# A change to a kernel

A Trainium2 kernel in Tile. Each change is traced through the code before it is run; then its result is given, and at the end why.

## The inputs

From the reference program:

~~~python
D_MODEL = 2048
BATCH = 1
SEQ = 512
DEPTH = 1
N_MIXERS = 3
PLE_DIM = 256
D_FF = 4 * D_MODEL
CHUNK = 64
EPS = 1e-6
GLA_HEADS = 4
GLA_DK = D_MODEL // 2 // GLA_HEADS
GLA_DV = D_MODEL // GLA_HEADS
GLA_GATE_RANK = 16
GLA_GATE_NORM = 16.0
HGRN_EXPAND = 128
HGRN_HEADS = D_MODEL // HGRN_EXPAND
HGRN_DK = HGRN_EXPAND
HGRN_DV = D_MODEL // HGRN_HEADS
SSM_EXPAND = 2
SSM_DINNER = SSM_EXPAND * D_MODEL
SSM_HEADDIM = 64
SSM_HEADS = SSM_DINNER // SSM_HEADDIM
SSM_GROUPS = 8
SSM_STATE = 128
SSM_CONV = 4
SSM_CONV_DIM = SSM_DINNER + 2 * SSM_GROUPS * SSM_STATE
N_GLA = len(range(0, DEPTH, N_MIXERS))
N_HGRN = len(range(1, DEPTH, N_MIXERS))
N_SSM = len(range(2, DEPTH, N_MIXERS))
kernel_name = 'hybrid_gla_hgrn2_mamba2_trunk'
~~~

The reference program's inputs, by name, type and shape:

~~~text
x: float32 [1, 512, 2048]
p: float32 [1, 1, 512, 256]
norm_mix: float32 [1, 2048]
norm_mlp: float32 [1, 2048]
norm_ple: float32 [1, 2048]
norm_final: float32 [2048]
w_up: float32 [1, 2048, 8192]
w_down: float32 [1, 8192, 2048]
w_ple_proj: float32 [1, 256, 2048]
w_ple_gate: float32 [1, 2048, 2048]
gla_w_in: float32 [1, 2048, 6160]
gla_w_gk2: float32 [1, 16, 1024]
gla_b_gk: float32 [1, 1024]
gla_gn: float32 [1, 512]
gla_w_out: float32 [1, 2048, 2048]
hgrn_lb_logits: float32 [1, 2048]
hgrn_w_in: float32 [0, 2048, 8192]
hgrn_gn: float32 [0, 128]
hgrn_w_out: float32 [0, 2048, 2048]
ssm_w_in: float32 [0, 2048, 10304]
ssm_conv_w: float32 [0, 4, 6144]
ssm_conv_b: float32 [0, 6144]
ssm_dt_bias: float32 [0, 64]
ssm_a_log: float32 [0, 64]
ssm_d: float32 [0, 64]
ssm_norm: float32 [0, 4096]
ssm_w_out: float32 [0, 4096, 2048]
~~~

## The kernel

This version passes the check below.

~~~python
from contextlib import ExitStack
import numpy as np
import concourse.bass as bass
import concourse.tile as tile
from concourse import mybir
from concourse._compat import with_exitstack
F32 = mybir.dt.float32
F32R = mybir.dt.float32r
U8 = mybir.dt.uint8
I32 = mybir.dt.int32
AF = mybir.ActivationFunctionType
ALU = mybir.AluOpType
P = 128
T = 512
D = 2048
DFF = 8192
NK = D // P
NTT = T // P
H = 4
DK = 256
DV = 512
RANK = 16
PLE = 256
EPS = 1e-6
HALVES = (64, 32, 16, 8, 4, 2, 1)
FFC = 1024
NFK = FFC // P
_INS = [
    "x", "p", "norm_mix", "norm_mlp", "norm_ple", "norm_final", "w_up", "w_down",
    "w_ple_proj", "w_ple_gate", "gla_w_in", "gla_w_gk2", "gla_b_gk", "gla_gn", "gla_w_out",
]
def shape_constants():
    ident = np.eye(P, dtype=np.float32)
    restart = np.ones((P, T), np.float32)
    restart[:, ::P] = 0.0
    s = np.arange(P)[:, None]
    c = np.arange(64)[None, :]
    masks = []
    for h in HALVES:
        lo = 2 * h * (c // h)
        m = ((s >= lo) & (s < lo + h)).astype(np.float32)
        masks.append(np.tile(m, (1, NTT)))
    masks.append(np.tile(np.eye(P, dtype=np.float32), (1, NTT)))
    return ident, restart, np.ascontiguousarray(np.concatenate(masks, axis=1))
@with_exitstack
def trunk_kernel(ctx, tc, a, out):
    nc = tc.nc
    const = ctx.enter_context(tc.tile_pool(name="const", bufs=1))
    wpool = ctx.enter_context(tc.tile_pool(name="wpool", bufs=4))
    spool = ctx.enter_context(tc.tile_pool(name="spool", bufs=34))
    small = ctx.enter_context(tc.tile_pool(name="small", bufs=8))
    mm = ctx.enter_context(tc.tile_pool(name="mm", bufs=6, space=bass.MemoryType.PSUM))
    at = ctx.enter_context(tc.tile_pool(name="at", bufs=2, space=bass.MemoryType.PSUM))
    dram = ctx.enter_context(tc.tile_pool(name="dram", bufs=1, space=bass.MemoryType.DRAM))
    def slot(shape, name, dtype=F32):
        return spool.tile(shape, dtype, tag="s", name=name)
    def tiny(shape, name):
        return small.tile(shape, F32, tag="tiny", name=name)
    def bank(name):
        return mm.tile([P, 512], F32, tag="mm", name=name)
    def abank(name):
        return at.tile([P, 512], F32, tag="at", name=name)
    ident = const.tile([P, P], F32, name="ident")
    nc.sync.dma_start(ident, a["c_ident"])
    ones = const.tile([P, P], F32, name="ones")
    nc.vector.memset(ones, 1.0)
    VOFF = {}
    vcols = const.tile([P, 64], F32, name="vcols")
    off = 0
    for n in ("norm_mix", "norm_mlp", "norm_ple", "gla_b_gk", "gla_gn"):
        VOFF[n] = off
        off += a[n].shape[1] // P
    vrows = [const.tile([n, P], F32, name=f"vrows{b}") for b, n in enumerate((16, off - 16))]
    for n in VOFF:
        k = a[n].shape[1] // P
        eng, dst = (nc.scalar, vrows[0]) if n == "norm_mix" else (nc.gpsimd, vrows[1][VOFF[n] - 16:VOFF[n] - 16 + k, :])
        eng.dma_start(dst, a[n].rearrange("o (k p) -> (o k) p", p=P))
    def vec_columns(b):
        n, o = ((16, 0), (off - 16, 16))[b]
        ps = bank(f"ps_vec{b}")
        nc.tensor.transpose(out=ps[:, :n], in_=vrows[b], identity=ident[:n, :n])
        nc.vector.tensor_copy(vcols[:, o:o + n], ps[:, :n])
    def vec(n, k):
        return vcols[:, VOFF[n] + k:VOFF[n] + k + 1]
    restart = const.tile([P, T], F32, name="restart")
    masks = const.tile([P, 256 * len(HALVES) + T], U8, name="masks")
    att_diag = const.tile([P, T], F32, name="att_diag")
    xT_d = dram.tile([NK, P, T], F32, name="xT_d")
    gated_d = dram.tile([NK, P, T], F32, name="gated_d")
    def load_w(src, shape, name):
        raw = wpool.tile(shape, F32, tag="raw", name=f"raw_{name}", bufs=3)
        nc.sync.dma_start(raw, src)
        hi = wpool.tile(shape, F32R, tag="whi", name=f"whi_{name}")
        nc.scalar.copy(hi, raw)
        lo = wpool.tile(shape, F32R, tag="wlo", name=f"wlo_{name}")
        nc.vector.tensor_tensor(out=lo, in0=raw, in1=hi.bitcast(F32), op=ALU.subtract)
        return hi, lo
    def w_rows(w, k0, nk, c0, nc_):
        return w[k0 * P:(k0 + nk) * P, c0:c0 + nc_].rearrange("(k p) c -> p k c", p=P)
    def mm3(ps, wa, wb, first, last):
        nc.tensor.matmul(ps, lhsT=wa[0], rhs=wb[0], start=first, stop=False)
        nc.tensor.matmul(ps, lhsT=wa[0], rhs=wb[1], start=False, stop=False)
        nc.tensor.matmul(ps, lhsT=wa[1], rhs=wb[0], start=False, stop=last)
    def hl(t):
        return t[:, 0, :], t[:, 1, :]
    def step(bg):
        if bg is not None:
            next(bg, None)
    def proj_a(w, k0, xs, c0, ncols, evac, bg=None, name="pa"):
        n = len(xs)
        for g in range(ncols // 256):
            pss = [bank(f"ps_{name}{g}_{i}") for i in range(2)]
            for k4 in range(n // 4):
                hi, lo = load_w(w_rows(w, k0 + 4 * k4, 4, c0 + 256 * g, 256), [P, 4, 256], f"{name}{g}_{k4}")
                for kk in range(4):
                    k = 4 * k4 + kk
                    for i in range(2):
                        s = slice(i * P, (i + 1) * P)
                        mm3(pss[i], (hi[:, kk, s], lo[:, kk, s]), hl(xs[k]), k == 0, k == n - 1)
                step(bg)
            for i in range(2):
                evac(2 * g + i, pss[i])
    def proj_b(w, xs, c0, evac, bg=None, name="pb"):
        n = len(xs)
        pss = [bank(f"ps_{name}_{t}") for t in range(NTT)]
        for k2 in range(n // 2):
            hi, lo = load_w(w_rows(w, 2 * k2, 2, c0, 512), [P, 2, 512], f"{name}_{k2}")
            for kk in range(2):
                k = 2 * k2 + kk
                for t in range(NTT):
                    s = slice(t * P, (t + 1) * P)
                    xh, xl = hl(xs[k])
                    mm3(pss[t], (xh[:, s], xl[:, s]), (hi[:, kk, :], lo[:, kk, :]), k == 0, k == n - 1)
            step(bg)
        for t in range(NTT):
            evac(t, pss[t])
    def rstd_of(ssum, n, w, name):
        ms = tiny([P, w], f"ms_{name}")
        nc.vector.tensor_scalar(out=ms, in0=ssum, scalar1=1.0 / n, scalar2=EPS, op0=ALU.mult, op1=ALU.add)
        hb = small.tile([P, w], I32, tag="tiny", name=f"hb_{name}")
        nc.vector.tensor_single_scalar(hb, ms.bitcast(I32), 1, op=ALU.arith_shift_right)
        y = tiny([P, w], f"y0_{name}")
        nc.vector.tensor_scalar(
            out=y.bitcast(I32), in0=hb, scalar1=-1.0, scalar2=float(0x5F3759DF), op0=ALU.mult, op1=ALU.add)
        for i in range(3):
            u = tiny([P, w], f"u{i}_{name}")
            nc.vector.tensor_tensor(out=u, in0=y, in1=y, op=ALU.mult)
            nc.vector.scalar_tensor_tensor(out=u, in0=ms, scalar=-0.5, in1=u, op0=ALU.mult, op1=ALU.mult)
            y2 = tiny([P, w], f"y{i + 1}_{name}")
            nc.vector.scalar_tensor_tensor(out=y2, in0=u, scalar=1.5, in1=y, op0=ALU.add, op1=ALU.mult)
            y = y2
        return y
    def token_sums(sq, name):
        ps = abank(f"ps_ts_{name}")
        for t in range(NTT):
            nc.tensor.matmul(ps[:, t:t + 1], lhsT=sq[:, t * P:(t + 1) * P], rhs=ones[:, :1], start=True, stop=True)
        return ps[:, :NTT]
    def bcast(r, dst, name):
        dg = slot([P, NTT, P], f"dg_{name}")
        nc.vector.tensor_tensor(
            out=dg, in0=ident.unsqueeze(1).broadcast_to([P, NTT, P]),
            in1=r.unsqueeze(2).broadcast_to([P, NTT, P]), op=ALU.mult)
        ps = abank(f"ps_bc_{name}")
        nc.tensor.matmul(ps, lhsT=ones, rhs=dg.rearrange("p a b -> p (a b)"), start=True, stop=True)
        nc.scalar.copy(dst, ps)
    x2 = a["x"].rearrange("o t d -> (o t) d")
    w_in = a["gla_w_in"].rearrange("o k c -> (o k) c")
    rb = const.tile([P, T], F32, name="rb")
    rtok = const.tile([P, NTT], F32, name="rtok")
    ssq = const.tile([P, 8, NTT], F32, name="ssq")
    X = [None] * NK
    def load(shape, name):
        return wpool.tile(shape, F32, tag="ld", name=name, bufs=3)
    xc = [None] * (NK // 2)
    def x_load(cc):
        xc[cc] = load([P, NTT, 256], f"x_{cc}")
        nc.sync.dma_start(xc[cc], x2[:, cc * 256:(cc + 1) * 256].rearrange("(j p) c -> p j c", p=P))
    def x_tile(k):
        ps = abank(f"ps_xT{k}")
        for j in range(NTT):
            nc.tensor.transpose(
                out=ps[:, j * P:(j + 1) * P], in_=xc[k // 2][:, j, (k % 2) * P:(k % 2 + 1) * P], identity=ident)
        if k == 0:
            vec_columns(0)
        xt = slot([P, 2, T], f"X_{k}", F32R)
        nc.scalar.activation(out=xt[:, 0, :], in_=ps, func=AF.Copy, scale=vec("norm_mix", k))
        nc.vector.scalar_tensor_tensor(
            out=xt[:, 1, :], in0=ps, scalar=vec("norm_mix", k), in1=xt[:, 0, :].bitcast(F32),
            op0=ALU.mult, op1=ALU.subtract)
        X[k] = xt
        raw = slot([P, T], f"xr_{k}")
        nc.vector.tensor_copy(raw, ps)
        nc.gpsimd.dma_start(xT_d[k], raw)
    def x_squares(cc):
        junk = slot([P, NTT, 256], f"xsq_{cc}")
        for j in range(NTT):
            nc.scalar.activation(
                out=junk[:, j, :], in_=xc[cc][:, j, :], func=AF.Square, accum_out=ssq[:, cc, j:j + 1])
    q = [None] * H
    k_ = [None] * H
    v = [None] * H
    og = [None] * H
    c_ = [None] * H
    def evac_q(h):
        q[h] = slot([P, 2, T], f"q_{h}")
        def f(i, ps):
            nc.vector.scalar_tensor_tensor(
                out=q[h][:, i, :], in0=ps, scalar=DK ** -0.5, in1=rb, op0=ALU.mult, op1=ALU.mult)
        return f
    def evac_k(h):
        k_[h] = slot([P, 2, T], f"k_{h}")
        def f(i, ps):
            nc.vector.tensor_tensor(out=k_[h][:, i, :], in0=ps, in1=rb, op=ALU.mult)
        return f
    ps_lr = bank("ps_lr")
    pss = [bank(f"ps_qk0_{i}") for i in range(4)]
    wqk = [None] * (NK // 4)
    def qk_weights(k4):
        wqk[k4] = [
            load_w(w_rows(w_in, 4 * k4, 4, 1024 * b, 256), [P, 4, 256], f"qk0_{b}_{k4}") for b in range(2)]
    def low_rank(k):
        wt = ws[k // 8][:, k % 8, :]
        if k:
            nc.tensor.matmul(ps_lr[:96, :], lhsT=wt[:, :96], rhs=X[k][:, 1, :], start=False, stop=False)
        nc.tensor.matmul(ps_lr, lhsT=wt, rhs=X[k][:, 0, :], start=k == 0, stop=k == NK - 1)
        if not k:
            nc.tensor.matmul(ps_lr[:96, :], lhsT=wt[:, :96], rhs=X[k][:, 1, :], start=False, stop=False)
    x_load(0)
    x_tile(0)
    qk_weights(0)
    x_tile(1)
    x_load(1)
    x_squares(0)
    ready = 2
    for k in range(NK):
        if k % 4 == 2 and k < NK - 2:
            qk_weights(k // 4 + 1)
        for i in range(4):
            hi, lo = wqk[k // 4][i // 2]
            s = slice((i % 2) * P, (i % 2 + 1) * P)
            mm3(pss[i], (hi[:, k % 4, s], lo[:, k % 4, s]), hl(X[k]), k == 0, k == NK - 1)
        if k == 0:
            vec_columns(1)
            lr_raw = slot([P, NK, RANK], "lr_raw")
            nc.gpsimd.dma_start(lr_raw, w_in[:, 6144:6160].rearrange("(k p) c -> p k c", p=P))
            ws = []
            for b in range(2):
                t = slot([P, NK // 2, P], f"lr_w{b}", F32R)
                nc.vector.memset(t.bitcast(F32), 0.0)
                nc.vector.tensor_copy(t, t.bitcast(F32))
                src = lr_raw[:, b * 8:(b + 1) * 8, :]
                for o in (0, 32, 64):
                    nc.scalar.copy(t[:, :, o:o + RANK], src)
                nc.vector.tensor_tensor(out=t[:, :, 96:96 + RANK], in0=src, in1=t[:, :, 0:RANK].bitcast(F32), op=ALU.subtract)
                ws.append(t)
        if k > 1:
            low_rank(k - 2)
        for _ in range(2):
            if ready < NK:
                if ready % 2 == 0 and ready // 2 + 1 < NK // 2:
                    x_load(ready // 2 + 1)
                x_tile(ready)
                if ready % 2:
                    x_squares(ready // 2)
                ready += 1
        if k == 2:
            w2_raw = slot([P, 1024], "w2_raw")
            nc.gpsimd.memset(w2_raw, 0.0)
            for b in (0, 32, 64, 96):
                nc.gpsimd.dma_start(w2_raw[b:b + RANK, :], a["gla_w_gk2"].rearrange("o r c -> (o r) c"))
            W2 = slot([P, 1024], "W2", F32R)
            nc.scalar.copy(W2, w2_raw)
            nc.vector.tensor_tensor(out=W2[64:96, :], in0=w2_raw[64:96, :], in1=W2[64:96, :].bitcast(F32), op=ALU.subtract)
            nc.gpsimd.dma_start(restart, a["c_restart"])
            nc.gpsimd.memset(att_diag, 0.0)
            nm = a["c_masks"].shape[1]
            for o in range(0, nm, 1024):
                w = min(1024, nm - o)
                mf = slot([P, w], f"mask_f{o}")
                nc.gpsimd.dma_start(mf, a["c_masks"][:, o:o + w])
                nc.gpsimd.tensor_copy(masks[:, o:o + w], mf)
        if k == NK - 4:
            ssum = tiny([P, NTT], "ssum_x")
            nc.vector.tensor_reduce(out=ssum, in_=ssq.rearrange("p c j -> p j c"), axis=mybir.AxisListType.X, op=ALU.add)
            r = rstd_of(ssum, D, NTT, "x")
            nc.vector.tensor_copy(rtok, r)
            bcast(rtok, rb, "x")
    low_rank(NK - 2)
    low_rank(NK - 1)
    fq, fk = evac_q(0), evac_k(0)
    lrs = slot([P, T], "lrs")
    nc.vector.tensor_tensor(out=lrs, in0=ps_lr, in1=rb, op=ALU.mult)
    L = slot([P, T], "L", F32R)
    nc.scalar.copy(L, lrs)
    nc.vector.tensor_tensor(out=L[32:64, :], in0=lrs[32:64, :], in1=L[32:64, :].bitcast(F32), op=ALU.subtract)
    for i in range(2):
        fq(i, pss[i])
    for i in range(2):
        fk(i, pss[2 + i])
    def decay(h):
        yield
        av = slot([P, 2, T], f"za_{h}")
        mn = slot([P, 2, T], f"zm_{h}")
        for d in range(2):
            f = 2 * h + d
            ps = bank(f"ps_z{h}_{d}")
            nc.tensor.matmul(ps, lhsT=W2[:, f * P:(f + 1) * P], rhs=L, start=True, stop=True)
            nc.scalar.activation(out=av[:, d, :], in_=ps, func=AF.Abs, bias=vec("gla_b_gk", f))
            nc.vector.tensor_scalar(
                out=mn[:, d, :], in0=ps, scalar1=vec("gla_b_gk", f), scalar2=0.0, op0=ALU.add, op1=ALU.min)
        yield
        nc.scalar.activation(out=av, in_=av, func=AF.Exp, scale=-1.0)
        nc.scalar.activation(out=av, in_=av, func=AF.Ln, bias=1.0)
        nc.vector.tensor_tensor(out=mn, in0=mn, in1=av, op=ALU.subtract)
        yield
        c_[h] = slot([P, 2, T], f"c_{h}")
        for d in range(2):
            nc.vector.tensor_tensor_scan(
                out=c_[h][:, d, :], data0=restart, data1=mn[:, d, :], initial=0.0, op0=ALU.mult, op1=ALU.add)
        yield
    def pair(t, hh):
        return t.rearrange("p d (b two h) -> p (d b) two h", two=2, h=hh)
    AH = [None] * 3
    yield_ = None
    def scores(h):
        c, qq, kk = c_[h], q[h], k_[h]
        psl = [None] * 4
        made = []
        def make(i):
            hh = HALVES[i]
            nb = 2 * T // (2 * hh)
            e = slot([P, 2, T], f"e_{h}_{i}")
            cv, ev = pair(c, hh), pair(e, hh)
            ref = cv[:, :, 0, hh - 1:hh].broadcast_to([P, nb, hh])
            nc.vector.tensor_tensor(out=ev[:, :, 0, :], in0=ref, in1=cv[:, :, 0, :], op=ALU.subtract)
            nc.vector.tensor_tensor(out=ev[:, :, 1, :], in0=cv[:, :, 1, :], in1=ref, op=ALU.subtract)
            nc.scalar.activation(out=e, in_=e, func=AF.Exp, scale=1.0 / 16)
            qt = slot([P, 2, T // 2], f"qt_{h}_{i}")
            nc.vector.tensor_tensor(
                out=qt.rearrange("p d (b h) -> p (d b) h", h=hh), in0=pair(qq, hh)[:, :, 1, :], in1=ev[:, :, 1, :],
                op=ALU.mult)
            nc.vector.tensor_tensor(out=e, in0=kk, in1=e, op=ALU.mult)
            return qt, e
        def use(i, qt, kt):
            if i % 2 == 0:
                psl[i // 2] = abank(f"ps_l_{h}_{i}")
            o = (i % 2) * 256
            for j in range(NTT):
                for d in range(2):
                    nc.tensor.matmul(
                        psl[i // 2][:, o + j * 64:o + (j + 1) * 64], lhsT=kt[:, d, j * P:(j + 1) * P],
                        rhs=qt[:, d, j * 64:(j + 1) * 64], start=d == 0, stop=d == 1)
        def put(i):
            hh = HALVES[i]
            o = (i % 2) * 256
            nc.vector.copy_predicated(
                out=att_diag.rearrange("p (b two h) -> p b two h", two=2, h=hh)[:, :, 1, :],
                mask=masks[:, i * 256:(i + 1) * 256].rearrange("p (b h) -> p b h", h=hh),
                data=psl[i // 2][:, o:o + 256].rearrange("p (b h) -> p b h", h=hh))
        n = len(HALVES)
        for i in range(n):
            made.append(make(i))
            yield
            if i:
                use(i - 1, *made[i - 1])
            if i % 2 == 0 and i:
                yield
                put(i - 2)
                put(i - 1)
        pr = slot([P, 2, T], f"pr_{h}")
        nc.vector.tensor_tensor(out=pr, in0=qq, in1=kk, op=ALU.mult)
        yield
        use(n - 1, *made[n - 1])
        for j in range(NTT):
            for d in range(2):
                nc.tensor.matmul(
                    psl[3][:, 256 + j:257 + j], lhsT=pr[:, d, j * P:(j + 1) * P], rhs=ones[:, :1],
                    start=d == 0, stop=d == 1)
        eq = slot([P, 2, T], f"eq_{h}")
        nc.scalar.activation(out=eq, in_=c, func=AF.Exp, scale=1.0 / 16)
        ek = slot([P, 2, T], f"ek_{h}")
        c3 = c.rearrange("p d (j t) -> p (d j) t", t=P)
        nc.vector.tensor_tensor(
            out=ek.rearrange("p d (j t) -> p (d j) t", t=P), in0=c3[:, :, P - 1:P].broadcast_to([P, 8, P]), in1=c3,
            op=ALU.subtract)
        nc.scalar.activation(out=ek, in_=ek, func=AF.Exp, scale=1.0 / 16)
        etot = tiny([P, 2, NTT], f"etot_{h}")
        nc.vector.tensor_copy(etot, eq.rearrange("p d (j t) -> p d j t", t=P)[:, :, :, P - 1])
        yield
        put(n - 1)
        nc.vector.copy_predicated(
            out=att_diag.rearrange("p (j t) -> p j t", t=P),
            mask=masks[:, 256 * n:256 * n + T].rearrange("p (j t) -> p j t", t=P),
            data=psl[3][:, 256:260].unsqueeze(2).broadcast_to([P, NTT, P]))
        nc.vector.tensor_tensor(out=eq, in0=qq, in1=eq, op=ALU.mult)
        nc.vector.tensor_tensor(out=ek, in0=kk, in1=ek, op=ALU.mult)
        yield
        pa, pb = abank(f"ps_off0_{h}"), abank(f"ps_off1_{h}")
        def off(dst, sj, t0, nt):
            for d in range(2):
                nc.tensor.matmul(
                    dst, lhsT=ek[:, d, sj * P:(sj + 1) * P], rhs=eq[:, d, t0 * P:(t0 + nt) * P],
                    start=d == 0, stop=d == 1)
        off(pa[:, 0:128], 0, 1, 1)
        off(pa[:, 384:512], 2, 3, 1)
        for d in range(2):
            nc.vector.tensor_scalar_mul(eq[:, d, 3 * P:], eq[:, d, 3 * P:], etot[:, d, 2:3])
            nc.vector.tensor_scalar_mul(ek[:, d, :P], ek[:, d, :P], etot[:, d, 1:2])
        yield
        off(pa[:, 128:384], 0, 2, 2)
        off(pb[:, 0:256], 1, 2, 2)
        yield
        parts = (
            (0, ((att_diag[:, 0:128], 0), (pa[:, 0:384], 128))),
            (1, ((att_diag[:, 128:256], 0), (pb[:, 0:256], 128))),
            (2, ((att_diag[:, 256:384], 0), (pa[:, 384:512], 128))),
        )
        for j, srcs in parts:
            AH[j] = slot([P, 2, T - j * P], f"AH_{h}_{j}", F32R)
            for s, o in srcs:
                w = s.shape[1]
                nc.scalar.copy(AH[j][:, 0, o:o + w], s)
                nc.vector.tensor_tensor(
                    out=AH[j][:, 1, o:o + w], in0=s, in1=AH[j][:, 0, o:o + w].bitcast(F32), op=ALU.subtract)
        yield
    G = [None] * H
    def evac_v(h):
        v[h] = [None] * NTT
        def f(t, ps):
            r = rtok[:, t:t + 1]
            if t == NTT - 1:
                vt = slot([P, DV], f"v_{h}_{t}")
                nc.scalar.activation(out=vt, in_=ps, func=AF.Copy, scale=r)
            else:
                vt = slot([P, 2, DV], f"v_{h}_{t}", F32R)
                nc.scalar.activation(out=vt[:, 0, :], in_=ps, func=AF.Copy, scale=r)
                nc.vector.scalar_tensor_tensor(
                    out=vt[:, 1, :], in0=ps, scalar=r, in1=vt[:, 0, :].bitcast(F32), op0=ALU.mult, op1=ALU.subtract)
            v[h][t] = vt
        return f
    def evac_og(h):
        G[h] = [slot([P, 2, T], f"og_{h}_{b}") for b in range(2)]
        def f(i, ps):
            g = G[h][i // 2]
            nc.vector.tensor_tensor(out=g[:, i % 2, :], in0=ps, in1=rb, op=ALU.mult)
            if i % 2:
                sg = slot([P, 2, T], f"sg_{h}_{i // 2}")
                nc.scalar.activation(out=sg, in_=g, func=AF.Sigmoid)
                for b in range(2):
                    nc.vector.scalar_tensor_tensor(
                        out=g[:, b, :], in0=sg[:, b, :], scalar=vec("gla_gn", i - 1 + b), in1=g[:, b, :],
                        op0=ALU.mult, op1=ALU.mult)
        return f
    GH = [None] * NK
    def load_gated(i):
        raw = load([P, T], f"gr_{i}")
        nc.gpsimd.dma_start(raw, gated_d[i])
        split_gated(i, raw)
    def split_gated(i, src):
        t = slot([P, 2, T], f"GH_{i}", F32R)
        nc.scalar.copy(t[:, 0, :], src)
        nc.vector.tensor_tensor(out=t[:, 1, :], in0=src, in1=t[:, 0, :].bitcast(F32), op=ALU.subtract)
        GH[i] = t
    def outputs(h):
        acc = slot([P, T], f"oacc_{h}")
        ys = [slot([P, 2, T], f"y_{h}_{b}") for b in range(2)]
        for i in range(4):
            ps = bank(f"ps_o{h}_{i}")
            s = slice(i * P, (i + 1) * P)
            for j in range(3):
                mm3(ps[:, j * P:], (v[h][j][:, 0, s], v[h][j][:, 1, s]), hl(AH[j]), j == 0, False)
            nc.tensor.matmul(ps[:, 3 * P:], lhsT=v[h][3][:, s], rhs=att_diag[:, 3 * P:], start=False, stop=True)
            if i == 0:
                nc.scalar.activation(out=acc, in_=ps, func=AF.Square)
            else:
                sq = slot([P, T], f"osq_{h}_{i}")
                nc.scalar.activation(out=sq, in_=ps, func=AF.Square)
                nc.vector.tensor_tensor(out=acc, in0=acc, in1=sq, op=ALU.add)
            nc.vector.tensor_tensor(out=ys[i // 2][:, i % 2, :], in0=ps, in1=G[h][i // 2][:, i % 2, :], op=ALU.mult)
            yield
        r = rstd_of(token_sums(acc, f"o{h}"), DV, NTT, f"o{h}")
        yield
        ro = slot([P, T], f"ro_{h}")
        bcast(r, ro, f"o{h}")
        yield
        for i in range(4):
            y = ys[i // 2][:, i % 2, :]
            nc.vector.tensor_tensor(out=y, in0=y, in1=ro, op=ALU.mult)
            if h < H - 1:
                nc.gpsimd.dma_start(gated_d[4 * h + i], y)
            else:
                split_gated(4 * h + i, y)
        yield
    def chain(*gens):
        for g in gens:
            if g is not None:
                yield from g
    def drain(g):
        for _ in g:
            pass
    for h in range(H):
        if h:
            bg = chain(outputs(h - 1), decay(h))
            proj_a(w_in, 0, X, 256 * h, 256, evac_q(h), bg, f"q{h}_")
            proj_a(w_in, 0, X, 1024 + 256 * h, 256, evac_k(h), bg, f"k{h}_")
            drain(bg)
            bg = scores(h)
        else:
            bg = chain(decay(h), scores(h))
        proj_b(w_in, X, 2048 + 512 * h, evac_v(h), bg, f"v{h}")
        proj_a(w_in, 0, X, 4096 + 512 * h, 512, evac_og(h), bg, f"og{h}_")
        drain(bg)
    bg = outputs(H - 1)
    for i in range(12):
        load_gated(i)
    drain(bg)
    h1 = [slot([P, 2, T], f"h_{i}") for i in range(NK // 2)]
    def h_of(i):
        return h1[i // 2][:, i % 2, :]
    U = [None] * NK
    acc2 = const.tile([P, T], F32, name="acc2")
    def gain_split(i, norm, first):
        t = slot([P, 2, T], f"U_{norm}_{i}", F32R)
        nc.scalar.activation(out=t[:, 0, :], in_=h_of(i), func=AF.Copy, scale=vec(norm, i))
        nc.vector.scalar_tensor_tensor(
            out=t[:, 1, :], in0=h_of(i), scalar=vec(norm, i), in1=t[:, 0, :].bitcast(F32),
            op0=ALU.mult, op1=ALU.subtract)
        U[i] = t
        if first:
            nc.scalar.activation(out=acc2, in_=h_of(i), func=AF.Square)
        else:
            sq = slot([P, T], f"sq_{norm}_{i}")
            nc.scalar.activation(out=sq, in_=h_of(i), func=AF.Square)
            nc.vector.tensor_tensor(out=acc2, in0=acc2, in1=sq, op=ALU.add)
    def evac_out(i, ps):
        xr = load([P, T], f"xres_{i}")
        nc.gpsimd.dma_start(xr, xT_d[i])
        nc.vector.tensor_tensor(out=h_of(i), in0=ps, in1=xr, op=ALU.add)
        gain_split(i, "norm_mlp", i == 0)
    w_out = a["gla_w_out"].rearrange("o k c -> (o k) c")
    proj_a(w_out, 0, GH, 0, D, evac_out, None, "wo")
    r2 = const.tile([P, T], F32, name="r2")
    bcast(rstd_of(token_sums(acc2, "mlp"), D, NTT, "mlp"), r2, "mlp")
    w_up = a["w_up"].rearrange("o k c -> (o k) c")
    w_dn = a["w_down"].rearrange("o k c -> (o k) c")
    UM = U
    U = [None] * NK
    for c in range(DFF // FFC):
        S = [None] * NFK
        def evac_up(i, ps):
            z = slot([P, T], f"z_{c}_{i}")
            nc.vector.scalar_tensor_tensor(out=z, in0=ps, scalar=0.0, in1=r2, op0=ALU.max, op1=ALU.mult)
            nc.scalar.activation(out=z, in_=z, func=AF.Square)
            t = slot([P, 2, T], f"S_{c}_{i}", F32R)
            nc.scalar.copy(t[:, 0, :], z)
            nc.vector.tensor_tensor(out=t[:, 1, :], in0=z, in1=t[:, 0, :].bitcast(F32), op=ALU.subtract)
            S[i] = t
        proj_a(w_up, 0, UM, FFC * c, FFC, evac_up, None, f"up{c}_")
        def evac_dn(i, ps):
            nc.vector.tensor_tensor(out=h_of(i), in0=h_of(i), in1=ps, op=ALU.add)
            if c == DFF // FFC - 1:
                gain_split(i, "norm_ple", i == 0)
        proj_a(w_dn, NFK * c, S, 0, D, evac_dn, None, f"dn{c}_")
    r3 = const.tile([P, NTT], F32, name="r3")
    nc.vector.tensor_copy(r3, rstd_of(token_sums(acc2, "ple"), D, NTT, "ple"))
    p_raw = slot([P, NTT, PLE], "p_raw")
    nc.gpsimd.dma_start(p_raw, a["p"].rearrange("l o (j p) c -> p (l o j) c", p=P))
    PT = []
    for k in range(PLE // P):
        ps = abank(f"ps_pT{k}")
        for j in range(NTT):
            nc.tensor.transpose(out=ps[:, j * P:(j + 1) * P], in_=p_raw[:, j, k * P:(k + 1) * P], identity=ident)
        t = slot([P, 2, T], f"PT_{k}", F32R)
        nc.scalar.copy(t[:, 0, :], ps)
        nc.vector.tensor_tensor(out=t[:, 1, :], in0=ps, in1=t[:, 0, :].bitcast(F32), op=ALU.subtract)
        PT.append(t)
    nf = [slot([P, 1024], f"nf_{b}") for b in range(2)]
    for b in range(2):
        nc.gpsimd.dma_start(
            nf[b], a["norm_final"][b * 1024:(b + 1) * 1024].rearrange("(o d) -> o d", o=1).broadcast_to([P, 1024]))
    w_pp = a["w_ple_proj"].rearrange("o k c -> (o k) c")
    w_pg = a["w_ple_gate"].rearrange("o k c -> (o k) c")
    hn = [[slot([P, 1024], f"hn_{t}_{b}") for b in range(2)] for t in range(NTT)]
    ssf = const.tile([P, NTT, 5], F32, name="ssf")
    GROUPS = ((0, 512), (512, 512), (1024, 512), (1536, 256), (1792, 256))
    def embed_weights(c0, w, gi):
        raw = load([P, 2, w], f"raw_wp{gi}")
        nc.sync.dma_start(raw, w_rows(w_pp, 0, 2, c0, w))
        hi = slot([P, 2, w], f"wph{gi}", F32R)
        nc.scalar.copy(hi, raw)
        lo = slot([P, 2, w], f"wpl{gi}", F32R)
        nc.vector.tensor_tensor(out=lo, in0=raw, in1=hi.bitcast(F32), op=ALU.subtract)
        return hi, lo
    def embed(t, gi, wp):
        c0, w = GROUPS[gi]
        ts_ = slice(t * P, (t + 1) * P)
        pp = abank(f"ps_ple{t}_{gi}")
        ph = abank(f"ps_h{t}_{gi}") if w == 512 else pp[:, w:]
        for k in range(2):
            mm3(pp[:, :w], (PT[k][:, 0, ts_], PT[k][:, 1, ts_]), (wp[0][:, k, :], wp[1][:, k, :]), k == 0, k == 1)
        for j in range(w // P):
            nc.tensor.transpose(out=ph[:, j * P:(j + 1) * P], in_=h_of(c0 // P + j)[:, ts_], identity=ident)
        return pp[:, :w], ph[:, :w]
    def finish(t, gi, psg, pp, ph):
        c0, w = GROUPS[gi]
        sg = slot([P, 512], f"gate{t}_{gi}")
        nc.scalar.activation(out=sg[:, :w], in_=psg[:, :w], func=AF.Sigmoid, scale=r3[:, t:t + 1])
        nc.vector.tensor_tensor(out=sg[:, :w], in0=sg[:, :w], in1=pp, op=ALU.mult)
        d = hn[t][c0 // 1024][:, c0 % 1024:c0 % 1024 + w]
        nc.vector.tensor_tensor(out=d, in0=sg[:, :w], in1=ph, op=ALU.add)
        nc.scalar.activation(out=sg[:, :w], in_=d, func=AF.Square, accum_out=ssf[:, t, gi:gi + 1])
        nc.vector.tensor_tensor(out=d, in0=d, in1=nf[c0 // 1024][:, c0 % 1024:c0 % 1024 + w], op=ALU.mult)
    for gi, (c0, w) in enumerate(GROUPS):
        nk = 1024 // w
        wp = embed_weights(c0, w, gi)
        if gi < len(GROUPS) - 1:
            pss = [bank(f"ps_g{gi}_{t}") for t in range(NTT)]
            for kb in range(NK // nk):
                hi, lo = load_w(w_rows(w_pg, nk * kb, nk, c0, w), [P, nk, w], f"wg{gi}_{kb}")
                for kk in range(nk):
                    k = nk * kb + kk
                    for t in range(NTT):
                        s = slice(t * P, (t + 1) * P)
                        mm3(pss[t][:, :w], (U[k][:, 0, s], U[k][:, 1, s]), (hi[:, kk, :], lo[:, kk, :]),
                            k == 0, k == NK - 1)
            for t in range(NTT):
                finish(t, gi, pss[t], *embed(t, gi, wp))
        else:
            wl = [load_w(w_rows(w_pg, nk * kb, nk, c0, w), [P, nk, w], f"wg{gi}_{kb}") for kb in range(NK // nk)]
            for t in range(NTT):
                s = slice(t * P, (t + 1) * P)
                pp, ph = embed(t, gi, wp)
                ps = bank(f"ps_g{gi}_{t}")
                for k in range(NK):
                    hi, lo = wl[k // nk]
                    mm3(ps[:, :w], (U[k][:, 0, s], U[k][:, 1, s]), (hi[:, k % nk, :], lo[:, k % nk, :]),
                        k == 0, k == NK - 1)
                finish(t, gi, ps, pp, ph)
                ssum = tiny([P, 1], f"ssf_{t}")
                nc.vector.tensor_reduce(out=ssum, in_=ssf[:, t:t + 1, :], axis=mybir.AxisListType.X, op=ALU.add)
                r = rstd_of(ssum, D, 1, f"f{t}")
                for b in range(4):
                    d = hn[t][b // 2][:, (b % 2) * 512:(b % 2 + 1) * 512]
                    if b % 2:
                        nc.scalar.activation(out=d, in_=d, func=AF.Copy, scale=r)
                    else:
                        nc.vector.tensor_scalar_mul(d, d, r)
                    nc.sync.dma_start(out[t * P:(t + 1) * P, b * 512:(b + 1) * 512], d)
def kernel(**inputs):
    import concourse.bacc as _bacc
    import concourse.tile as _tile
    from concourse.bass_utils import run_bass_kernel_spmd as _run
    nc = _bacc.Bacc("TRN2", target_bir_lowering=False, num_devices=1, dynamic_dma_scratch_size=4096)
    arrays, aps = {}, {}
    def give(name, arr):
        arr = np.ascontiguousarray(arr)
        arrays[f"in_{name}"] = arr
        aps[name] = nc.dram_tensor(
            f"in_{name}", arr.shape, mybir.dt.from_np(arr.dtype), kind="ExternalInput").ap()
    for name in _INS:
        give(name, inputs[name])
    for name, arr in zip(("c_ident", "c_restart", "c_masks"), shape_constants()):
        give(name, arr)
    out = nc.dram_tensor("out_0", (T, D), F32, kind="ExternalOutput").ap()
    with _tile.TileContext(nc) as tc:
        trunk_kernel(tc, aps, out)
    r = _run(nc, [arrays], core_ids=[0])
    return r.results[0]["out_0"].reshape(1, T, D)
~~~

## The check

Each version is built for the chip and then run in the instruction-level simulator with its race detector on. The run must end, and the outputs must be finite and agree with the reference within bounds. A version can fail by a data race, a semaphore race, a deadlock, NaN or inf, wrong values, a read of memory that it has not written, or a refusal by the build. The simulator fills memory that was never written with NaN and refuses most reads of bytes that still belong to an earlier tile. Tile gives a tile its slot at its first write; tiles of one tag take their slots in the order in which the code first writes them, while other ready work may be reordered; a deadlock over slots is found when the kernel is built.

## Change 1, to the kernel above

~~~diff
--- before.py
+++ after.py
@@ -22,7 +22,8 @@
 RANK = 16
 PLE = 256
 EPS = 1e-6
-HALVES = (64, 32, 16, 8, 4, 2, 1)
+QUARTERS = (16, 4, 1)
+REGIONS = ((0, 96), (96, 160), (160, 192))
 FFC = 1024
 NFK = FFC // P
 _INS = [
@@ -34,12 +35,13 @@
     restart = np.ones((P, T), np.float32)
     restart[:, ::P] = 0.0
     s = np.arange(P)[:, None]
-    c = np.arange(64)[None, :]
     masks = []
-    for h in HALVES:
-        lo = 2 * h * (c // h)
-        m = ((s >= lo) & (s < lo + h)).astype(np.float32)
-        masks.append(np.tile(m, (1, NTT)))
+    for h in QUARTERS:
+        m = np.zeros((P, 2, 192), np.float32)
+        for i, (a, b) in enumerate(REGIONS):
+            blk = np.arange(b - a) // ((3 - i) * h)
+            m[:, :, a:b] = ((s // (4 * h) == blk) & (s % (4 * h) // h == i))[:, None, :]
+        masks.append(m.reshape(P, -1))
     masks.append(np.tile(np.eye(P, dtype=np.float32), (1, NTT)))
     return ident, restart, np.ascontiguousarray(np.concatenate(masks, axis=1))
 @with_exitstack
@@ -47,7 +49,7 @@
     nc = tc.nc
     const = ctx.enter_context(tc.tile_pool(name="const", bufs=1))
     wpool = ctx.enter_context(tc.tile_pool(name="wpool", bufs=4))
-    spool = ctx.enter_context(tc.tile_pool(name="spool", bufs=34))
+    spool = ctx.enter_context(tc.tile_pool(name="spool", bufs=31))
     small = ctx.enter_context(tc.tile_pool(name="small", bufs=8))
     mm = ctx.enter_context(tc.tile_pool(name="mm", bufs=6, space=bass.MemoryType.PSUM))
     at = ctx.enter_context(tc.tile_pool(name="at", bufs=2, space=bass.MemoryType.PSUM))
@@ -83,7 +85,7 @@
     def vec(n, k):
         return vcols[:, VOFF[n] + k:VOFF[n] + k + 1]
     restart = const.tile([P, T], F32, name="restart")
-    masks = const.tile([P, 256 * len(HALVES) + T], U8, name="masks")
+    masks = const.tile([P, 384 * len(QUARTERS) + T], U8, name="masks")
     att_diag = const.tile([P, T], F32, name="att_diag")
     xT_d = dram.tile([NK, P, T], F32, name="xT_d")
     gated_d = dram.tile([NK, P, T], F32, name="gated_d")
@@ -318,64 +320,95 @@
             nc.vector.tensor_tensor_scan(
                 out=c_[h][:, d, :], data0=restart, data1=mn[:, d, :], initial=0.0, op0=ALU.mult, op1=ALU.add)
         yield
-    def pair(t, hh):
-        return t.rearrange("p d (b two h) -> p (d b) two h", two=2, h=hh)
     AH = [None] * 3
-    yield_ = None
     def scores(h):
         c, qq, kk = c_[h], q[h], k_[h]
-        psl = [None] * 4
-        made = []
-        def make(i):
-            hh = HALVES[i]
-            nb = 2 * T // (2 * hh)
-            e = slot([P, 2, T], f"e_{h}_{i}")
-            cv, ev = pair(c, hh), pair(e, hh)
-            ref = cv[:, :, 0, hh - 1:hh].broadcast_to([P, nb, hh])
-            nc.vector.tensor_tensor(out=ev[:, :, 0, :], in0=ref, in1=cv[:, :, 0, :], op=ALU.subtract)
-            nc.vector.tensor_tensor(out=ev[:, :, 1, :], in0=cv[:, :, 1, :], in1=ref, op=ALU.subtract)
-            nc.scalar.activation(out=e, in_=e, func=AF.Exp, scale=1.0 / 16)
-            qt = slot([P, 2, T // 2], f"qt_{h}_{i}")
-            nc.vector.tensor_tensor(
-                out=qt.rearrange("p d (b h) -> p (d b) h", h=hh), in0=pair(qq, hh)[:, :, 1, :], in1=ev[:, :, 1, :],
-                op=ALU.mult)
-            nc.vector.tensor_tensor(out=e, in0=kk, in1=e, op=ALU.mult)
-            return qt, e
-        def use(i, qt, kt):
-            if i % 2 == 0:
-                psl[i // 2] = abank(f"ps_l_{h}_{i}")
-            o = (i % 2) * 256
+        e = slot([P, 2, T], f"e64_{h}")
+        c2 = c.rearrange("p d (j two t) -> p (d j) two t", two=2, t=64)
+        k2 = kk.rearrange("p d (j two t) -> p (d j) two t", two=2, t=64)
+        q2 = qq.rearrange("p d (j two t) -> p (d j) two t", two=2, t=64)
+        e2 = e.rearrange("p two (g t) -> p two g t", t=64)
+        ref = c2[:, :, 0, 63:64].broadcast_to([P, 8, 64])
+        nc.vector.tensor_tensor(out=e2[:, 0], in0=ref, in1=c2[:, :, 0, :], op=ALU.subtract)
+        nc.vector.tensor_tensor(out=e2[:, 1], in0=c2[:, :, 1, :], in1=ref, op=ALU.subtract)
+        nc.scalar.activation(out=e, in_=e, func=AF.Exp, scale=1.0 / 16)
+        nc.vector.tensor_tensor(out=e2[:, 0], in0=k2[:, :, 0, :], in1=e2[:, 0], op=ALU.mult)
+        nc.vector.tensor_tensor(out=e2[:, 1], in0=q2[:, :, 1, :], in1=e2[:, 1], op=ALU.mult)
+        yield
+        ps = abank(f"ps_l64_{h}")
+        for j in range(NTT):
+            for d in range(2):
+                nc.tensor.matmul(
+                    ps[:64, j * 64:(j + 1) * 64], lhsT=e2[:, 0, d * NTT + j], rhs=e2[:, 1, d * NTT + j],
+                    start=d == 0, stop=d == 1)
+        def put64():
+            nc.vector.tensor_copy(
+                att_diag.rearrange("p (j t) -> p j t", t=P)[:64, :, 64:],
+                ps[:64, :256].rearrange("p (j t) -> p j t", t=64))
+        def make(n):
+            g = 4 * n
+            kt = kk
+            c4 = c.rearrange("p d (b f t) -> p (d b) f t", f=4, t=n)
+            nb = 2 * T // g
+            if n > 1:
+                kt = slot([P, 2, T], f"kt_{h}_{n}")
+                nc.vector.tensor_tensor(
+                    out=kt.rearrange("p d (b t) -> p (d b) t", t=n),
+                    in0=c.rearrange("p d (b t) -> p (d b) t", t=n)[:, :, n - 1:n].broadcast_to([P, 4 * nb, n]),
+                    in1=c.rearrange("p d (b t) -> p (d b) t", t=n), op=ALU.subtract)
+                nc.scalar.activation(out=kt, in_=kt, func=AF.Exp, scale=1.0 / 16)
+                nc.vector.tensor_tensor(out=kt, in0=kk, in1=kt, op=ALU.mult)
+            qt = spool.tile([P, 2, NTT, 192], F32, tag="qt", name=f"qt_{h}_{n}", bufs=2)
+            def region(i):
+                a, b = REGIONS[i]
+                return qt.rearrange("p d j x -> p (d j) x")[:, :, a:b].rearrange(
+                    "p g (b f t) -> p g b f t", f=3 - i, t=n)
+            def later(x, i):
+                return x.rearrange("p d (g b f t) -> p (d g) b f t", g=NTT, f=4, t=n)[:, :, :, i + 1:, :]
+            for i in range(3):
+                ref = c.rearrange("p d (g b f t) -> p (d g) b f t", g=NTT, f=4, t=n)[:, :, :, i:i + 1, n - 1:n]
+                nc.vector.tensor_tensor(
+                    out=region(i), in0=later(c, i), in1=ref.broadcast_to([P, 8, P // g, 3 - i, n]), op=ALU.subtract)
+            nc.scalar.activation(out=qt, in_=qt, func=AF.Exp, scale=1.0 / 16)
+            for i in range(3):
+                nc.vector.tensor_tensor(out=region(i), in0=later(qq, i), in1=region(i), op=ALU.mult)
+            return kt, qt
+        def use(n, kt, qt):
+            pss = [abank(f"ps_l{n}_{h}_{b}") for b in range(2)]
             for j in range(NTT):
                 for d in range(2):
                     nc.tensor.matmul(
-                        psl[i // 2][:, o + j * 64:o + (j + 1) * 64], lhsT=kt[:, d, j * P:(j + 1) * P],
-                        rhs=qt[:, d, j * 64:(j + 1) * 64], start=d == 0, stop=d == 1)
-        def put(i):
-            hh = HALVES[i]
-            o = (i % 2) * 256
-            nc.vector.copy_predicated(
-                out=att_diag.rearrange("p (b two h) -> p b two h", two=2, h=hh)[:, :, 1, :],
-                mask=masks[:, i * 256:(i + 1) * 256].rearrange("p (b h) -> p b h", h=hh),
-                data=psl[i // 2][:, o:o + 256].rearrange("p (b h) -> p b h", h=hh))
-        n = len(HALVES)
-        for i in range(n):
-            made.append(make(i))
+                        pss[j // 2][:, (j % 2) * 192:(j % 2 + 1) * 192], lhsT=kt[:, d, j * P:(j + 1) * P],
+                        rhs=qt[:, d, j, :], start=d == 0, stop=d == 1)
+            return pss
+        def put(n, pss):
+            m0 = 384 * QUARTERS.index(n)
+            for b in range(2):
+                for i, (x, y) in enumerate(REGIONS):
+                    def cut(t):
+                        return t.rearrange("p (g x) -> p g x", g=2)[:, :, x:y].rearrange(
+                            "p g (b f t) -> p g b f t", f=3 - i, t=n)
+                    nc.vector.copy_predicated(
+                        out=att_diag[:, b * 256:(b + 1) * 256].rearrange(
+                            "p (g b f t) -> p g b f t", g=2, f=4, t=n)[:, :, :, i + 1:, :],
+                        mask=cut(masks[:, m0:m0 + 384]), data=cut(pss[b][:, :384]))
+        made = make(QUARTERS[0])
+        yield
+        put64()
+        yield
+        for x, n in enumerate(QUARTERS):
+            pss = use(n, *made)
             yield
-            if i:
-                use(i - 1, *made[i - 1])
-            if i % 2 == 0 and i:
-                yield
-                put(i - 2)
-                put(i - 1)
+            put(n, pss)
+            if x < 2:
+                made = make(QUARTERS[x + 1])
+            yield
         pr = slot([P, 2, T], f"pr_{h}")
         nc.vector.tensor_tensor(out=pr, in0=qq, in1=kk, op=ALU.mult)
-        yield
-        use(n - 1, *made[n - 1])
-        for j in range(NTT):
-            for d in range(2):
-                nc.tensor.matmul(
-                    psl[3][:, 256 + j:257 + j], lhsT=pr[:, d, j * P:(j + 1) * P], rhs=ones[:, :1],
-                    start=d == 0, stop=d == 1)
+        nc.vector.tensor_tensor(out=pr[:, 0, :], in0=pr[:, 0, :], in1=pr[:, 1, :], op=ALU.add)
+        yield
+        psd = abank(f"ps_diag_{h}")
+        nc.tensor.matmul(psd, lhsT=ones, rhs=pr[:, 0, :], start=True, stop=True)
         eq = slot([P, 2, T], f"eq_{h}")
         nc.scalar.activation(out=eq, in_=c, func=AF.Exp, scale=1.0 / 16)
         ek = slot([P, 2, T], f"ek_{h}")
@@ -387,11 +420,7 @@
         etot = tiny([P, 2, NTT], f"etot_{h}")
         nc.vector.tensor_copy(etot, eq.rearrange("p d (j t) -> p d j t", t=P)[:, :, :, P - 1])
         yield
-        put(n - 1)
-        nc.vector.copy_predicated(
-            out=att_diag.rearrange("p (j t) -> p j t", t=P),
-            mask=masks[:, 256 * n:256 * n + T].rearrange("p (j t) -> p j t", t=P),
-            data=psl[3][:, 256:260].unsqueeze(2).broadcast_to([P, NTT, P]))
+        nc.vector.copy_predicated(out=att_diag, mask=masks[:, 384 * len(QUARTERS):], data=psd)
         nc.vector.tensor_tensor(out=eq, in0=qq, in1=eq, op=ALU.mult)
         nc.vector.tensor_tensor(out=ek, in0=kk, in1=ek, op=ALU.mult)
         yield
@@ -513,6 +542,7 @@
     bg = outputs(H - 1)
     for i in range(12):
         load_gated(i)
+        step(bg)
     drain(bg)
     h1 = [slot([P, 2, T], f"h_{i}") for i in range(NK // 2)]
     def h_of(i):
~~~

### Trace

1. The diff in order.
- `HALVES` becomes `QUARTERS = (16, 4, 1)` and `REGIONS`.
- `shape_constants` builds three masks of [128, 2, 192] in place of seven of 256 columns, then the identity.
- `spool` goes from `bufs=34` to `bufs=31` (tag "s").
- `masks` becomes 384*3 + 512 columns of U8.
- `scores` is rewritten: `e64`, `ps_l64`, `kt`, `qt` under a new tag "qt" with bufs=2, `put64`, two "at" banks per level, `psd`.
- The diagonal now comes from `ones` times `pr`, with one `copy_predicated`.
- `step(bg)` is added after each `load_gated(i)`.

2. Masks. For h=16, region 0 is columns 0 to 96: `blk = arange(96)//48` gives blocks 0 and 1, each with 3 quarters of 16. The condition selects s in quarter 0 of block blk. For h=1, region 2 has 32 columns and blk runs 0 to 31, with s%4 == 2. The width is 384*3 + 512 = 1664, which matches the const tile. The copy loop takes 1024 and then 640 columns. The diagonal slice starts at 1152 and is 512 wide. This agrees.

3. Space. `qt` is 2*4*192*4 = 6144 bytes per partition, and two of them take 12288. Three "s" slots of 4096 are given up, also 12288. `masks` falls from 2304 to 1664 bytes. The total does not grow, so room is not the problem.

4. The 64 level. `e2[:, 0]` is [P, 8, 64] and holds k times its decay; `e2[:, 1]` holds q times its decay. Both halves are written before the Exp reads all of `e`. The matmul's lhsT `e2[:, 0, d*NTT+j]` has 64 columns, so the output is partitions 0 to 63. `put64` reads exactly `ps[:64, :256]`, which the four j groups wrote, each group closed over d before the next opens. No unwritten byte is read there.

5. Level n=16. `g` is 64 and `P // g` is 2. `later(c, 0)` is [P, 8, 2, 3, 16]; `region(0)` covers 96 columns as 2 blocks of 3 by 16. The reference broadcasts to [P, 8, 2, 3, 16]. For n=1 the shape is [P, 8, 32, 3-i, 1]. The regions 96 + 64 + 32 fill all 192 columns, so the Exp over `qt` reads only written data. Are four free dimensions legal for a `tensor_tensor`? In `c` the g and b steps merge (128 = 4n*P/g) and f, t are contiguous; in `qt`, b, f and t are contiguous. Each of these two operands is therefore a two-step pattern after merging. Whether the builder merges them is not printed.

6. PSUM in `use`. Each bank holds two j slices of 192, thus 384 columns, inside 512. Two "at" banks are live, and each level's banks are read by `put` before the next level's are written. `ps_l64` is read by `put64` before the second bank of n=16 is needed. `psd` is a full bank of 512 columns; VectorE reads it with `masks` and writes `att_diag` in SBUF, so only one tensor input is in PSUM, as the Trainium skill's PSUM page allows. For the diagonal, `pr[:, 0, :]` receives the sum of both d halves before the matmul with `ones`, so every partition gets the column sum. The identity mask keeps only the diagonal.

7. `step(bg)` in the gated loop. `outputs(3)` has four yields for i, one after `rstd_of`, one after `bcast` and a last one: seven. Twelve steps exhaust it and `next(bg, None)` tolerates that; `drain` then does nothing. `split_gated` fills GH 12 to 15 inside it. All sixteen are set before `proj_a(w_out...)`.

8. Is `bufs=31` enough outside `scores`? Tag "s" serves the whole kernel, so the other phases have to be counted. In the output projection GH takes 16, while `h1` and U grow. Group 7 needs banks freed by group 4 (six "mm" banks, two a group), so evacuations through i=9 come before it. At `h_of(9)` the live set is 16 GH + 5 `h1` + 9 U = 30, plus `sq` = 31. That point can pass: group 7 then runs and GH is released.

9. The feed-forward phase, c=0. `h1 = [slot([P, 2, T], ...) for i in range(NK // 2)]` is 8 slots, live throughout the feed-forward phase. `UM = U` is 16 slots, read by `proj_a(w_up, 0, UM, FFC * c, ...)` for every c up to 7. That is 24 held, leaving 31 - 24 = 7. `FFC` is 1024, so `NFK` is 8 and `evac_up` makes eight tiles `S_0_0` to `S_0_7` with `slot`, plus a `z` for each.

10. Can an S tile be released before the eighth is written? `proj_a(w_dn, NFK * c, S, 0, D, ...)` has n=8 and eight column groups, and each group runs k from 0 to 7 over all of S. `S_0_0` is last read in group 7. Groups 0, 1 and 2 take the six banks; group 3 needs group 0's banks, whose evacuation follows `k == n - 1`, the matmul on `S_0_7`. So no S tile can be freed before `S_0_7` is written.

11. Run by hand. After i=5 the slots are 24 + 6 = 30. `z_0_6` takes the 31st, and `S_0_6` must be written from it while z is still live: 32 would be needed. Even with z counted as nothing, S needs 8 of 7. The former 34 held 24 + 8 + one `z` = 33, which fits.

12. Does another release break the wait? UM is freed only after `up` of c=7, whose evacuations write S tiles later in the same tag, and tiles of one tag are first written in code order. `h1` is read and rewritten by `evac_dn` and later read by `embed`. GH is already gone by then, X too. `qt` has its own tag and its three slots' worth of bytes cannot serve "s". Nothing remains to release a slot: S waits on dn, dn waits on S.

13. Weighing. The rewritten scores trace as consistent, with an open point only on pattern rank. The lowered pool count cannot hold 8 + 16 + 8 live tiles, on every schedule, and slot cycles are found at build. The forecast is a deadlock over tag "s" in the first feed-forward chunk.

Verdict before the run: it deadlocks (chance of passing: 4 in 100).

### Result

The version deadlocked.

~~~text
DeadlockException: Deadlock detected!
Tile raw_wp3_15243 (needed by I-15244, InstDMACopy from kernel.py::618) is waiting for a slot of tag 'ld' of pool 'wpool' (bufs=3); all of that tag's slots are held by raw_wp0_14277, raw_wp1_14599, raw_wp2_14921.
Tile S_0_6_6267 (needed by I-6268, InstTensorCopy from kernel.py::585) is waiting for a slot of tag 's' of pool 'spool' (bufs=31); all of that tag's slots are held by S_0_0_5865, S_0_1_5871, S_0_2_5999, S_0_3_6005, S_0_4_6133, S_0_5_6139, U_norm_mlp_0_4715, U_norm_mlp_10_5413, U_norm_mlp_11_5422, U_norm_mlp_12_5553, U_norm_mlp_13_5562, U_norm_mlp_14_5693, U_norm_mlp_15_5702, U_norm_mlp_1_4722, U_norm_mlp_2_4853, U_norm_mlp_3_4862, U_norm_mlp_4_4993, U_norm_mlp_5_5002, U_norm_mlp_6_5133, U_norm_mlp_7_5142, U_norm_mlp_8_5273, U_norm_mlp_9_5282, h_0_4581, h_1_4582, h_2_4583, h_3_4584, h_4_4585, h [cut]
Tile whi_dn0_3_0_6472 (needed by I-6473, InstTensorCopy from kernel.py::96) is waiting for a slot of tag 'whi' of pool 'wpool' (bufs=4); all of that tag's slots are held by whi_dn0_0_1_6310, whi_dn0_1_1_6374, whi_dn0_2_0_6408, whi_dn0_2_1_6438.
Tile ps_dn0_2_1_6405 (needed by I-6415, InstMatmult from kernel.py::103) is waiting for a slot of tag 'mm' of pool 'mm' (bufs=6); all of that tag's slots are held by ps_dn0_0_0_6276, ps_dn0_0_1_6277, ps_dn0_1_0_6340, ps_dn0_1_1_6341, ps_dn0_2_0_6404, ps_up0_3_1_6143.
Tile raw_dn0_4_1_6564 (needed by I-6565, InstDMACopy from kernel.py::94) is waiting for a slot of tag 'raw' of pool 'wpool' (bufs=3); all of that tag's slots are held by raw_dn0_3_0_6470, raw_dn0_3_1_6500, raw_dn0_4_0_6534.
If the tiles on a line above must be live at the same time, raise bufs= for their tag or give some of them another tag.
  line 695, in kernel: with _tile.TileContext(nc) as tc:
~~~

## Trying a fix

Steps 9 to 12 found this: `S_0_6` waits for tag "s" at `bufs=31`; the cut holder list shows six S and sixteen U tiles. The repair restores 34 slots and funds them by moving `qt` to tag "ld", idle during the heads, as two 3072-byte halves.

~~~diff
--- before.py
+++ after.py
@@ -50,5 +50,5 @@
     const = ctx.enter_context(tc.tile_pool(name="const", bufs=1))
     wpool = ctx.enter_context(tc.tile_pool(name="wpool", bufs=4))
-    spool = ctx.enter_context(tc.tile_pool(name="spool", bufs=31))
+    spool = ctx.enter_context(tc.tile_pool(name="spool", bufs=34))
     small = ctx.enter_context(tc.tile_pool(name="small", bufs=8))
     mm = ctx.enter_context(tc.tile_pool(name="mm", bufs=6, space=bass.MemoryType.PSUM))
@@ -359,18 +359,22 @@
                 nc.scalar.activation(out=kt, in_=kt, func=AF.Exp, scale=1.0 / 16)
                 nc.vector.tensor_tensor(out=kt, in0=kk, in1=kt, op=ALU.mult)
-            qt = spool.tile([P, 2, NTT, 192], F32, tag="qt", name=f"qt_{h}_{n}", bufs=2)
-            def region(i):
+            qt = [load([P, NTT, 192], f"qt_{h}_{n}_{d}") for d in range(2)]
+            def region(i, d):
                 a, b = REGIONS[i]
-                return qt.rearrange("p d j x -> p (d j) x")[:, :, a:b].rearrange(
-                    "p g (b f t) -> p g b f t", f=3 - i, t=n)
-            def later(x, i):
-                return x.rearrange("p d (g b f t) -> p (d g) b f t", g=NTT, f=4, t=n)[:, :, :, i + 1:, :]
-            for i in range(3):
-                ref = c.rearrange("p d (g b f t) -> p (d g) b f t", g=NTT, f=4, t=n)[:, :, :, i:i + 1, n - 1:n]
-                nc.vector.tensor_tensor(
-                    out=region(i), in0=later(c, i), in1=ref.broadcast_to([P, 8, P // g, 3 - i, n]), op=ALU.subtract)
-            nc.scalar.activation(out=qt, in_=qt, func=AF.Exp, scale=1.0 / 16)
-            for i in range(3):
-                nc.vector.tensor_tensor(out=region(i), in0=later(qq, i), in1=region(i), op=ALU.mult)
+                return qt[d][:, :, a:b].rearrange("p g (b f t) -> p g b f t", f=3 - i, t=n)
+            def quarters(x, d):
+                return x[:, d, :].rearrange("p (g b f t) -> p g b f t", g=NTT, f=4, t=n)
+            def later(x, i, d):
+                return quarters(x, d)[:, :, :, i + 1:, :]
+            for d in range(2):
+                for i in range(3):
+                    ref = quarters(c, d)[:, :, :, i:i + 1, n - 1:n]
+                    nc.vector.tensor_tensor(
+                        out=region(i, d), in0=later(c, i, d),
+                        in1=ref.broadcast_to([P, NTT, P // g, 3 - i, n]), op=ALU.subtract)
+                nc.scalar.activation(out=qt[d], in_=qt[d], func=AF.Exp, scale=1.0 / 16)
+                for i in range(3):
+                    nc.vector.tensor_tensor(
+                        out=region(i, d), in0=later(qq, i, d), in1=region(i, d), op=ALU.mult)
             return kt, qt
         def use(n, kt, qt):
@@ -380,5 +384,5 @@
                     nc.tensor.matmul(
                         pss[j // 2][:, (j % 2) * 192:(j % 2 + 1) * 192], lhsT=kt[:, d, j * P:(j + 1) * P],
-                        rhs=qt[:, d, j, :], start=d == 0, stop=d == 1)
+                        rhs=qt[d][:, j, :], start=d == 0, stop=d == 1)
             return pss
         def put(n, pss):
~~~

The feed-forward peak of 33 fits 34 slots, and the byte total stays below the original by 640. Tag "ld" has three slots: each level needs two, and `use` reads the previous pair before the next `make`. The x loads come earlier and the gated loads later, so no cycle appears. The remaining risk is the five-dimension patterns or a value error in the rewritten scores that the deadlock hid. Chance of passing: 83 in 100.

The patched version passed the check.

The pass confirms that 34 "s" slots with `qt` in "ld" end the deadlock and that values agree; the patched version was not run on a chip. The patch cures the fault. It gives up keeping two whole `qt` tiles at once, since the three "ld" slots of 4096 bytes hold one 3072-byte half each, thus one pair and a half, and issues the `qt` work per `d`. No run tested the "ld" move alone, and the printed code shows no other place to mend.

## Why change 1 failed

The rule, from the check's text on slots and the message: tiles of one tag that must be live together cannot exceed its bufs. Before the change 34 slots covered the feed-forward peak of 33 with one to spare. Nothing else in the feed-forward code guarded it, so taking three slots to pay for `qt` left 31, two short of that peak.

On a chip. The build stops while the instructions are being ordered, so no program exists and nothing reaches a chip.

The trace in hindsight. Steps 9 to 12 decided it and hold. Step 8 counted 31 at `h_of(9)` and let the output projection through; the message bears this out, since all sixteen `U_norm_mlp` tiles were written. Step 12 is right that the bytes of `qt` under its own tag cannot serve "s"; the patched version gives them back. Step 5 left open the patterns of `later` and `region`. The patched version passes with them cut to one `d` at a time, so its pass settles that form and not the form which spans both halves.

To carry over. When a change lowers the bufs of a tag shared by the whole kernel, count the tiles of that tag that must be live together in every phase, temporaries included, not just in the code rewritten.
